# A change to a kernel

A Trainium2 kernel in raw Bass. Each change is traced through the code before it is run; then its result is given, and at the end why.

## The inputs

From the reference program:

~~~python
D_MODEL = 1024
BATCH = 1
SEQ = 1024
DEPTH = 1
GRID_W = 64
CTX_LEN = 256
MLA_HEADS = 8
QK_NOPE = 64
QK_ROPE = 32
V_HEAD = 64
Q_LORA = 384
KV_LORA = 256
Q_BLOCK = 128
ROPE_THETA = 10000.0
MLA_SCALE = (QK_NOPE + QK_ROPE) ** -0.5
M_HEADS = 4
M_DQK = 64
M_DV = 128
CHUNK = 128
N_EXPERTS = 32
TOP_K = 4
D_FF = 1024
SWIGLU_LIMIT = 7.0
SWIGLU_ALPHA = 1.702
MOE_BLOCK = 128
EPS = 1e-6
MLA_WIDTH = MLA_HEADS * V_HEAD
MLSTM_WIDTH = M_HEADS * M_DV
MIX_WIDTH = MLA_WIDTH + MLSTM_WIDTH
IN_SPLITS = (Q_LORA, KV_LORA, QK_ROPE, M_HEADS * M_DQK, M_HEADS * M_DQK, MLSTM_WIDTH, MLSTM_WIDTH, 4 * M_HEADS)
IN_WIDTH = sum(IN_SPLITS)
kernel_name = "hybrid_mla_mlstm_moe_dit_block"
_drawn_inputs = setup_inputs
def setup_inputs(seed: int = 0) -> dict:
    key = jax.random.key(seed)
    ks = jax.random.split(key, 24)
    L, D = DEPTH, D_MODEL
    nrm = lambda k, shape, scale: jax.random.normal(k, shape, jnp.float32) * scale
    gain = lambda k, shape: 1.0 + nrm(k, shape, 0.05)
    b_gates = (nrm(ks[9], (L, 4, M_HEADS), 0.3) + jnp.array([0.0, 3.0, 0.0, 3.0], jnp.float32)[None, :, None]).reshape(L, 4 * M_HEADS)
    return {
        "x": nrm(ks[0], (BATCH, SEQ, D), 1.0),
        "c": nrm(ks[1], (BATCH, D), 1.0),
        "ctx": nrm(ks[2], (BATCH, CTX_LEN, D), 1.0),
        "c_ctx": nrm(ks[3], (D,), 1.0),
        "w_mod": nrm(ks[4], (L, D, 6 * D), D ** -0.5),
        "b_mod": nrm(ks[5], (L, 6 * D), 0.01),
        "norm1_g": gain(ks[6], (L, D)),
        "w_in": nrm(ks[7], (L, D, IN_WIDTH), D ** -0.5),
        "b_gates": b_gates,
        "q_norm_g": gain(ks[8], (L, Q_LORA)),
        "w_uq": nrm(ks[10], (L, Q_LORA, MLA_HEADS * (QK_NOPE + QK_ROPE)), Q_LORA ** -0.5),
        "kv_norm_g": gain(ks[11], (L, KV_LORA)),
        "w_ukv": nrm(ks[12], (L, KV_LORA, MLA_HEADS * (QK_NOPE + V_HEAD)), KV_LORA ** -0.5),
        "m_norm_g": gain(ks[13], (L, MLSTM_WIDTH)),
        "w_out": nrm(ks[14], (L, MIX_WIDTH, D), MIX_WIDTH ** -0.5),
        "norm2_g": gain(ks[15], (L, D)),
        "router_w": nrm(ks[16], (L, D, N_EXPERTS), D ** -0.5),
        "router_b": nrm(ks[17], (L, N_EXPERTS), 0.01),
        "w_gu": nrm(ks[18], (L, N_EXPERTS, D, 2 * D_FF), D ** -0.5),
        "b_gu": nrm(ks[19], (L, N_EXPERTS, 2 * D_FF), 0.01),
        "w_down": nrm(ks[20], (L, N_EXPERTS, D_FF, D), D_FF ** -0.5),
        "b_down": nrm(ks[21], (L, N_EXPERTS, D), 0.01),
        "final_norm_g": gain(ks[22], (D,)),
    }
def setup_inputs(seed=0):
    import zlib
    import numpy as np
    out = dict(_drawn_inputs(seed))
    spreads = {}
    factors = {'q_norm_g': 6.347, 'router_b': 3.201, 'b_gu': 8.0, 'b_down': 8.0}
    for name, (base, spread) in spreads.items():
        noise = np.random.default_rng([zlib.crc32(name.encode()), seed]).standard_normal(out[name].shape)
        drawn = base * np.exp(spread * noise) if base else spread * noise
        out[name] = __import__('jax').numpy.asarray(drawn.astype(out[name].dtype))
    for name, factor in factors.items():
        out[name] = (out[name] * factor).astype(out[name].dtype)
    return out
~~~

## The kernel

This version passes the check below. Parts that the changes do not touch are left out, as marked.

~~~python
from contextlib import contextmanager
import numpy as np
import concourse.bass as bass
from concourse import mybir
F32 = mybir.dt.float32
F32R = mybir.dt.float32r
BF16 = mybir.dt.bfloat16
I32 = mybir.dt.int32
U32 = mybir.dt.uint32
ALU = mybir.AluOpType
ACT = mybir.ActivationFunctionType
AX = mybir.AxisListType
P = 128
D = 1024
KD = D // P
SEQ = 1024
CTX = 256
TX = SEQ // P
TC = CTX // P
NT = TC + TX
KEYS = SEQ + CTX
EPS = 1e-6
QL, KVL, NOPE, ROPE, VH, HEADS = 384, 256, 64, 32, 64, 8
MH, MQK, MV = 4, 64, 128
# ... lines 25 to 41 left out
    def sem(name):
        taken.append(nc.alloc_semaphore(f"{phase}_{name}"))
        return taken[-1]
# ... lines 45 to 47 left out
    def __init__(self, eng, sem, start=0):
        self.eng, self.sem, self.start, self.n = eng, sem, start, 0
# ... lines 50 to 65 left out
def phase_modulation(nc, a, m, PS):
    WIDE = 2 * D
    with semaphores(nc, "modulation") as sem:
# ... lines 69 to 73 left out
        s_v, s_vt, s_ld = sem("vec_rows_in"), sem("vec_rows_transposed"), sem("loads_done")
# ... lines 75 to 80 left out
        with nc.Block() as block:
# ... lines 82 to 91 left out
            def _(pool):
                pool.memset(m.csilu[:, :, :], 0.0)
                pool.memset(m.ident[:, :], 0.0).then_inc(s_id, 1)
# ... lines 95 to 98 left out
            def _(dve):
# ... lines 100 to 103 left out
                dve.sem_inc(s_col, 1)
# ... lines 105 to 123 left out
            def _(pe):
                pe.wait_ge(s_id, 2)
                pe.wait_ge(s_rows, 32)
                pe.transpose(PS[:, 2, 0:16], crow[:, :], m.ident[0:16, 0:16]).then_inc(s_ct, 1)
                pe.wait_ge(s_v, 6 * 16)
                pe.transpose(PS[:, 3, 0:N_COLS], vrows[:, :], m.ident[0:N_COLS, 0:N_COLS]).then_inc(s_vt, 1)
# ... lines 130 to 137 left out
                for q in range(4):
                    tr = pe.transpose(PS[:, 1, q * P:(q + 1) * P], mrows[:, q * P:(q + 1) * P], m.ident[:, :])
                tr.then_inc(s_t, 1)
            @block.scalar
            def _(act):
                bsrc = a["b_mod"][:, 0:WIDE].rearrange("l (r p) -> (l r) p", p=P)
                for x in range(2):
                    act.dma_start(vrows[16 * x:16 * x + 16, :], bsrc).then_inc(s_v, 16)
                for name, r in (("norm1_g", R_N1), ("q_norm_g", R_QN), ("kv_norm_g", R_KVN), ("m_norm_g", R_MN)):
                    src = a[name].rearrange("l (r p) -> (l r) p", p=P)
                    act.dma_start(vrows[r:r + src.shape[0], :], src).then_inc(s_v, 16)
# ... lines 149 to 153 left out
def phase_projection(nc, a, m, PS):
    with semaphores(nc, "projection") as sem:
# ... lines 156 to 161 left out
        s_qr, s_kr = sem("cq_rstd_ready"), sem("ckv_rstd_ready")
# ... lines 163 to 183 left out
        T = PS[:, 6:8, :].rearrange("p b n -> p (b n)")
# ... lines 185 to 198 left out
        with nc.Block() as block:
# ... lines 200 to 203 left out
            def _(sp):
# ... lines 205 to 208 left out
                def tile(t, j, kind):
                    if kind >= 2:
# ... lines 211 to 214 left out
                        sp.dma_start(wm[:, :, :], wm_src[:, :, bass.ds((t - TC) * 512 + M_G1, 512)]).then_inc(s_wm, 16)
# ... lines 216 to 234 left out
            def _(act):
# ... lines 236 to 254 left out
                act.sem_inc(s_mr, 1)
                x_stats(Chain(act, s_ca), 0, 0, 0)
                hx_copy(0, 0, 0)
                def tile(t, j, kind):
# ... lines 259 to 272 left out
                    if x:
                        act.wait_ge(s_mq, t - TC + 1)
                        act.activation(m.mqT[:, :, bass.ds((t - TC) * P, P)], PS[:, 5, 0:2 * P].rearrange("p (c n) -> p c n", c=2),
                                       ACT.Copy, scale=MQK ** -0.5).then_inc(s_emq, 1)
                        act.wait_ge(s_mr, t - TC + 1)
                        act.activation(mraw[:, :], PS[:, 5, 2 * P:3 * P], ACT.Copy).then_inc(s_mk, 1)
# ... lines 279 to 288 left out
                    act.activation(m.g16[:, t, :], PS[:, 4, 256:272], ACT.Copy).then_inc(s_e4, 1)
# ... lines 290 to 297 left out
            def _(dve):
# ... lines 299 to 313 left out
                for j in range(2):
                    dve.sem_inc(s_ms[j], 16)
                x_norm(0, 0, 0)
                hx_copy(0, 0, 0)
                def tile(t, j, kind):
# ... lines 319 to 324 left out
                    if x:
                        dve.wait_ge(s_qr, t - TC + 1)
                        dve.tensor_scalar(cqn[:, :], PS[:, 0, 0:QL], st[:, 5:6], None, ALU.mult)
                    dve.wait_ge(s_kr, t + 1)
# ... lines 329 to 354 left out
            def _(pe):
                def x_transposes(t, j, kind):
# ... lines 357 to 360 left out
                    for k in range(KD):
                        tr = pe.transpose(T[:, k * P:(k + 1) * P], xn[:, k * P:(k + 1) * P], m.ident[:, :])
                    tr.then_inc(s_xT, 1)
                pe.sem_inc(s_cTa, TC)
                pe.sem_inc(s_emq, 1)
                pe.sem_inc(s_mk, 1)
# ... lines 367 to 373 left out
                def tile(t, j, kind):
# ... lines 375 to 420 left out
                    pe.transpose(T[0:ROPE, 6 * P:7 * P], krn[:, :], m.ident[:, :]).then_inc(s_cT, 1)
                tiles(pe, tile)
def phase_mlstm(nc, a, m, PS):
    ROWS = 64
    with semaphores(nc, "mlstm") as sem:
# ... lines 426 to 436 left out
        items, end = m.run(m.W, [
# ... lines 438 to 443 left out
        items, end = m.run(m.R1, [
# ... lines 445 to 451 left out
        items, end = m.run(m.R1 + 32768 + 8 * KEYS, [
# ... lines 453 to 459 left out
        kwt, ptt, cst, qz, qw = (kwt0, kwt1), (ptt0, ptt1), (cst0, cst1), (qz0, qz1), (qw0, qw1)
# ... lines 461 to 467 left out
        with nc.Block() as block:
# ... lines 469 to 491 left out
            def _(act):
# ... lines 493 to 503 left out
                def k_copy(x, t, d):
                    act.wait_ge(s_num, x)
                    act.activation(mkc[d][:, :], m.mk[:, t, :], ACT.Copy).then_inc(s_mkc, 1)
# ... lines 507 to 520 left out
            def _(dve):
# ... lines 522 to 537 left out
                dve.sem_inc(s_fa, 1)
# ... lines 539 to 592 left out
                dve.sem_inc(s_qcd, 2)
                base = chain.n
                def weigh_k(n, t, d):
                    dve.wait_ge(s_u, n - 2) if not isinstance(n, int) or n > 2 else None
# ... lines 597 to 612 left out
                def prepare(i, d):
# ... lines 614 to 616 left out
                    for e in range(2):
                        ins = dve.tensor_copy(qz[d][64 * e:64 * e + 64, e:MH:2, :], m.mqT[64 * e:64 * e + 64, :, bass.ds((t - TC) * P, P)])
# ... lines 619 to 625 left out
                def latent(i, d, first, more=True):
# ... lines 627 to 631 left out
                    if more:
# ... lines 633 to 638 left out
                    c.done(dve.reciprocal(small[:, 2, :], small[:, 1, :]))
# ... lines 640 to 658 left out
            def _(pe):
                pe.sem_inc(s_num, 2)
                pe.sem_inc(s_pt, 1)
                pe.sem_inc(s_h, 1)
                pe.sem_inc(s_kt, 1)
                pe.sem_inc(s_e, 1)
                pe.sem_inc(s_qw, 1)
                pe.wait_ge(s_cst, 2)
                pe.wait_ge(s_pad, 1)
                for g, bank in ((gi, 0), (gf, 3)):
                    for t in range(NT):
                        tr = pe.transpose(PS[0:ROWS, bank + t // 4, (t % 4) * P:(t % 4 + 1) * P], g[:, t, :], m.ident[:, :])
                tr.then_inc(s_gT, 1)
                pe.wait_ge(s_exd, 4)
                for q, r in enumerate((ra, rwi, rem, rws)):
                    for t in range(NT):
                        x = q * NT + t
                        tr = pe.transpose(PS[:, x // 8, (x % 8) * ROWS:(x % 8 + 1) * ROWS], r[:, t * P:(t + 1) * P], m.ident[0:ROWS, 0:ROWS])
                tr.then_inc(s_qc, 1)
# ... lines 678 to 681 left out
                def products(n, t, d):
                    pe.wait_ge(s_kw, n)
                    if not isinstance(n, int) or n > 1:
                        pe.wait_ge(s_c, n - 1)
                    for h in range(MH):
                        mm = pe.matmul(PS[:, 4, (h // 2) * 256:(h // 2) * 256 + MV + 1], kwt[d][:, h, :], m.vaug[:, t, h, :],
                                       start=(h % 2 == 0), stop=(h % 2 == 1), skip_group_check=True)
# ... lines 689 to 692 left out
                def prepare(i, d):
# ... lines 694 to 697 left out
                    for c in range(2):
                        tr = pe.transpose(PS[:, 3, c * P:(c + 1) * P], mkc[d][:, c * P:(c + 1) * P], m.ident[:, :])
                    tr.then_inc(s_ktp, 1)
                    pe.wait_ge(s_e, x)
                    pe.wait_ge(s_qw, x)
                    for h in range(MH):
                        pe.matmul(PS[:, 1, h * P:(h + 1) * P], sel[:, 4 * d + h, :], rm[:, bass.ds(t * P, P)],
                                  start=(h == 0), stop=False, skip_group_check=True)
                    pe.matmul(PS[:, 1, :].rearrange("p (h n) -> p h n", h=MH), identb[:, :],
                              maskb[:, d, :].rearrange("p (o n) -> p o n", o=1).to_broadcast([P, MH, P]),
                              start=False, stop=True, skip_group_check=True)
                    for h in range(MH):
                        mm = pe.matmul(PS[:, 2, h * P:(h + 1) * P], sel[:, 4 * d + h, :], rwi[:, bass.ds(t * P, P)], start=True, stop=True)
                    mm.then_inc(s_mb, 1)
                def latent(i, d, more=True):
# ... lines 713 to 720 left out
                    if more:
# ... lines 722 to 726 left out
                    for h in range(MH):
                        pe.matmul(NUM[:, h, 0:MV + 1], qw[d][:, h, :], cst[d][:, h // 2, :], start=True, stop=False, skip_group_check=True)
                        mm = pe.matmul(NUM[:, h, 0:MV + 1], ptt[d][:, h, :], m.vaug[:, t, h, :], start=False, stop=True, skip_group_check=True)
# ... lines 730 to 732 left out
                    for d in range(2):
                        latent(i, d)
                latent(NT - 1, 0)
                latent(NT - 1, 1, False)
def phase_attention(nc, a, m, PS):
    DQ = NOPE + ROPE
# ... lines 739 to 745 stand in the diff
        s_rot, s_kr = sem("rotated_weights_ready"), sem("shared_keys_and_ones_ready")
        s_krh, s_krl = sem("shared_keys_hi"), sem("shared_keys_lo")
        s_kp, s_qp, s_vp = sem("k_projected"), sem("q_projected"), sem("v_projected")
# ... lines 749 to 755 stand in the diff
        base = m.W + 4 * TX * MH * MV
        items, end = m.run(base, [
            ("attn", [P, TX, HEADS * VH], F32), ("qTh0", [DQ + 1, SEQ], F32R), ("qTh1", [DQ + 1, SEQ], F32R),
# ... lines 759 to 767 stand in the diff
        (probT, vall), at_end = m.run(end, [("probT", [P, NT, HALF], F32), ("vall", [P, NT, HEADS, VH + 1], F32)])
        assert at_end <= 229344
        wv = m.at("wv", [P, KVL // P, HEADS, VH], F32, end)
        assert end + 4 * KVL // P * HEADS * VH <= m.R1 + 32768
        (v0, v1), _ = m.run(m.after_w_out, [("v0", [P, NT, VH + 1], F32), ("v1", [P, NT, VH + 1], F32)])
        qTh, qTl, kTh, kTl, v, wqh, wkh = (qTh0, qTh1), (qTl0, qTl1), (kTh0, kTh1), (kTl0, kTl1), (v0, v1), (wq0, wq1), (wk0, wk1)
        uq = a["w_uq"].rearrange("l (k p) (h n) -> p (l k) h n", p=P, n=DQ)
# ... lines 775 to 780 stand in the diff
                for j in range(2):
                    body(2 * i + (j + 1), 1 - j, True)
            body(HEADS - 3, 1, True)
            body(HEADS - 2, 0, True)
            body(HEADS - 1, 1, False)
# ... lines 786 to 793 stand in the diff
                load(0, 0)
                for k in range(KVL // P):
                    sp.dma_start(wv[:, k, :, :], ukv[:, k, :, NOPE:]).then_inc(s_wv, 16)
                load(1, 1)
                sp.dma_start(m.w_out[:, :, :], a["w_out"].rearrange("l (k p) n -> p (l k) n", p=P)).then_inc(s_wo, 16)
# ... lines 799 to 808 stand in the diff
                    act.activation(kTh[j][0:NOPE, :], flat[0:NOPE, 0:KEYS], ACT.Copy).then_inc(s_kh, 1)
                def head_v(h, j):
                    act.activation(v[j].rearrange("p t (o n) -> p t o n", o=1), vall[:, :, bass.ds(h, 1), :], ACT.Copy).then_inc(s_vh, 1)
# ... lines 812 to 820 stand in the diff
                    act.wait_ge(s_gl, h + 1)
                    act.activation(msv[:, 1, :], msln[:, :], ACT.Exp, scale=-0.5).then_inc(s_gr, 1)
                def exps(h, lo, hi):
# ... lines 824 to 852 stand in the diff
                def swap(h, j):
                    dve.wait_ge(s_w[j], 16 * (h - j) + 32)
                    dve.tensor_copy(wqh[j][:, :, DQ:DQ + 16], wqh[j][:, :, DQ - 16:DQ])
                    dve.tensor_copy(wqh[j][:, :, DQ + 16:P], wqh[j][:, :, NOPE:NOPE + 16]).then_inc(s_rot, 1)
                def k_lo(h, j):
                    dve.wait_ge(s_kh, h + 1)
                    dve.tensor_tensor(kTl[j][0:NOPE, :], flat[0:NOPE, 0:KEYS], kTh[j][0:NOPE, :].bitcast(F32), ALU.subtract).then_inc(s_kl, 1)
                def q_rope(h):
                    dve.wait_ge(s_qp, h + 1)
                    for c in range(2):
                        cols = slice(512 * c, 512 * c + 512)
                        dve.tensor_scalar(qraw[0:NOPE, cols], PS[0:NOPE, S0 + c, :], SCALE, None, ALU.mult)
                        dve.tensor_tensor(qraw[NOPE:DQ, cols], PS[NOPE:DQ, S0 + c, :], cst[NOPE:DQ, cols], ALU.mult)
                        dve.tensor_tensor(rtmp[NOPE:DQ, :], PS[96:128, S0 + c, :], cst[96:128, cols], ALU.mult).then_inc(s_qc, 1)
                        dve.wait_ge(s_qc, 4 * h + (2 * c + 1))
                        ins = dve.tensor_tensor(qraw[NOPE:DQ, cols], qraw[NOPE:DQ, cols], rtmp[NOPE:DQ, :], ALU.add)
                        ins.then_inc(s_qc, 1)
                        dve.wait_ge(s_qc, 4 * h + (2 * c + 2))
                    dve.sem_inc(s_qr, 1)
                def q_lo(h, j):
                    dve.wait_ge(s_qh, h + 1)
                    dve.tensor_tensor(qTl[j][0:DQ, :], qraw[:, :], qTh[j][0:DQ, :].bitcast(F32), ALU.subtract).then_inc(s_ql, 1)
                def maxima(h, lo, hi):
# ... lines 876 to 895 stand in the diff
                def mixer_square(h):
                    c, x, o = Chain(dve, s_gc, 10 * h), row_tile(m.hsum, h), row_tile(m.og, h)
                    dve.tensor_tensor(rtmp[:, :], x, x, ALU.mult).then_inc(s_gc, 1)
                    dve.tensor_scalar(o, o, 1.0, None, ALU.add).then_inc(s_gc, 1)
                    dve.wait_ge(s_gc, 10 * h + 2)
                    c.n = 2
                    c.done(dve.tensor_reduce(msv[:, 2, :], rtmp[:, :].rearrange("p (h n) -> p h n", h=MH), AX.X, ALU.add))
                    dve.tensor_scalar(msv[:, 0, :], msv[:, 2, :], 1.0 / MV, EPS, ALU.mult, ALU.add).then_inc(s_gv, 1)
                    dve.reciprocal(o, o).then_inc(s_gc, 1)
                def mixer_gate(h):
                    c, x, o = Chain(dve, s_gc, 10 * h + 4), row_tile(m.hsum, h), row_tile(m.og, h)
                    v, r, tmp = msv[:, 0, :], msv[:, 1, :], msv[:, 3, :]
                    dve.wait_ge(s_gr, h + 1)
                    c.done(dve.tensor_tensor(tmp, r, r, ALU.mult))
                    c.done(dve.tensor_tensor(tmp, tmp, v, ALU.mult))
                    c.done(dve.tensor_scalar(tmp, tmp, -0.5, 1.5, ALU.mult, ALU.add))
                    c.done(dve.tensor_tensor(r, r, tmp, ALU.mult))
# ... lines 913 to 918 stand in the diff
                dve.wait_ge(s_krh, 1)
                for kl, kh in zip(kTl, kTh):
# ... lines 921 to 976 stand in the diff
                    for k in range(KVL // P):
                        mm = pe.matmul(PS[:, T0 + t % 3, :], m.ckvT[:, k, t * P:(t + 1) * P], wv[:, k, :, :],
                                       start=(k == 0), stop=(k == KVL // P - 1))
                    mm.then_inc(s_vp, 1)
# ... lines 981 to 998 stand in the diff
                        mm = pe.matmul(PS[:, T0 + n % 3, :], k[j][:, t * P:(t + 1) * P], x[j][:, q], start=(i == 0), stop=(i == 2))
                    mm.then_inc(s_st, 1)
                def weigh(h, j, half, t):
                    if t == 0:
# ... lines 1003 to 1054 stand in the diff
        s_bi, s_rw, s_bp = sem("expert_biases_in"), sem("router_weights_in"), sem("expert_bias_parts")
        s_x = [sem("x_in0"), sem("x_in1")]
        s_cd = sem("out_chain_dve")
        s_tc, s_tca, s_tcd = sem("catT_in_psum"), sem("catT_lo_kept"), sem("catT_hi_kept")
        s_mm, s_x2 = sem("mixed_projected"), sem("residual_ready")
        s_ssq, s_xv, s_xr = sem("x2_square_sum"), sem("x2_variance"), sem("x2_rstd_raw")
# ... lines 1061 to 1064 left out
        items, end = m.run(m.after_w_out, [
# ... lines 1066 to 1068 left out
        g1bc, s2bc, sh2bc, n2bc, rw = items
        assert end <= m.W
        items, end = m.run(m.W + 8 * TX * MH * MV, [
# ... lines 1072 to 1075 left out
        catT0, catT1, x0, x1, x20, x21, h20, h21, h2T, junk, xst = items
# ... lines 1077 to 1086 left out
        with nc.Block() as block:
# ... lines 1088 to 1114 left out
            def _(pool):
                c = Chain(pool, s_bp)
                pool.wait_ge(s_bi, 96)
                for lo in range(0, 2 * FF + D, BC):
                    cols = slice(lo, lo + BC)
# ... lines 1120 to 1127 left out
            def _(act):
                act.preload_act_table_set("natural_log_exp_and_others")
                def keep(t, j):
                    act.wait_ge(s_tc, t + 1)
                    act.activation(catT[j][:, 0:4, :], PS[:, 6, :].rearrange("p (k n) -> p k n", k=4), ACT.Copy).then_inc(s_tca, 1)
                def h2t(t):
                    act.wait_ge(s_th, t + 1)
                    act.activation(h2T[:, 0:4, :], PS[:, 4, :].rearrange("p (k n) -> p k n", k=4), ACT.Copy).then_inc(s_tha, 1)
# ... lines 1136 to 1200 left out
            def _(pe):
                def cat_transposes(t):
# ... lines 1203 to 1205 left out
                    for k in range(KD):
                        half = (m.attn, m.hsum)[k // 4]
                        tr = pe.transpose(PS[:, 6 + k // 4, (k % 4) * P:(k % 4 + 1) * P], half[:, t, (k % 4) * P:(k % 4 + 1) * P], m.ident[:, :])
                    tr.then_inc(s_tc, 1)
# ... lines 1210 to 1213 left out
                def h2_transposes(t, j):
# ... lines 1215 to 1217 left out
                    for k in range(KD):
                        tr = pe.transpose(PS[:, 4 + k // 4, (k % 4) * P:(k % 4 + 1) * P], h2[j][:, k * P:(k + 1) * P], m.ident[:, :])
                    tr.then_inc(s_th, 1)
# ... lines 1221 to 1243 left out
NW = 12
# ... lines 1245 to 1260 left out
def phase_route(nc, a, m, PS):
    TK = TX * TOPK
    with semaphores(nc, "route") as sem:
# ... lines 1264 to 1266 left out
        s_pair, s_tab = sem("pair_codes_ready"), sem("tables_in_psum")
        m.expert_w, after_w, m.load_weights = expert_weights(a, m)
        items, end = m.run(after_w, [
# ... lines 1270 to 1286 left out
        with nc.Block() as block:
# ... lines 1288 to 1299 left out
            def _(pe):
# ... lines 1301 to 1306 left out
                mm.then_inc(s_tab, 1)
            @block.vector
            def _(dve):
# ... lines 1310 to 1365 left out
                dve.sem_inc(s_pair, 1)
# ... lines 1367 to 1376 left out
                dve.wait_ge(s_tab, 1)
# ... lines 1378 to 1382 left out
def phase_experts(nc, a, m, PS):
    H = FF // 2
    SLOTS = 4
# ... lines 1386 to 1390 left out
    with semaphores(nc, "experts") as sem:
# ... lines 1392 to 1399 left out
        items, end = m.run(SB0 + 4608 + NW * 8192, [(f"wh{c}", [P, 2048], F32R) for c in range(SLOTS)] + [(f"wl{c}", [P, 2048], F32R) for c in range(SLOTS)]
# ... lines 1401 to 1419 left out
        with nc.Block() as block:
            @block.sync
            def _(sp):
                sp.dma_start(g2bc[:, :], a["mod"][0:1, M_G2:M_G2 + D].to_broadcast([P, D])).then_inc(s_gb, 16)
                for c in range(NW):
                    sp.sem_inc(s_w[c], 32 if c < 8 else 16)
# ... lines 1426 to 1432 left out
            def _(pool):
                n = count(pool)
                def gather():
                    pool.indirect_dma_start(out=xg[:, :], out_offset=None, in_=a["h2"],
                                            in_offset=bass.IndirectOffsetOnAxis(ap=idxg[:, 0:1], axis=0)).then_inc(s_xg, 16)
                pool.sem_inc(s_yf, 1)
# ... lines 1439 to 1441 left out
                with pool.Fori(0, n) as i:
                    pool.wait_ge(s_tp, 4 * i + 2)
                    pool.tensor_copy(idxg[:, :], m.tokens[:, bass.ds(i + 1, 1)]).then_inc(s_pc, 1)
                    pool.tensor_copy(idxs[:, :], m.tokens[:, bass.ds(i, 1)]).then_inc(s_pc, 1)
                    pool.wait_ge(s_pc, 2 * i + 3)
                    pool.sem_inc(s_step, 1)
                    gather()
                    pool.wait_ge(s_y, i + 2)
                    pool.sem_inc(s_step, 1)
# ... lines 1451 to 1453 left out
                    pool.sem_inc(s_yf, 1)
# ... lines 1455 to 1531 left out
            def _(act):
                n = count(act)
                act.preload_act_table_set("silu_and_others")
                def keep(dst, half, which, scale=1.0):
                    act.wait_ge(s_tp, which)
                    act.activation(dst[0][:, 4 * half:4 * half + 4, :], bank4(half), ACT.Copy, scale=scale).then_inc(s_eh, 1)
                def split(c, e, used):
# ... lines 1539 to 1542 left out
                    act.activation(wh[c % SLOTS][:, :], w[c][:, :], ACT.Copy).then_inc(s_hi, 1)
# ... lines 1544 to 1577 left out
            def _(dve):
# ... lines 1579 to 1587 left out
                dve.sem_inc(s_y, 1)
# ... lines 1589 to 1594 left out
                with dve.Fori(0, n) as i:
# ... lines 1596 to 1618 left out
                    dve.tensor_copy(sel[:, :], m.esel[:, bass.ds(i + 1, 1)].to_broadcast([96, P])).then_inc(s_sel, 1)
# ... lines 1620 to 1632 left out
def phase_final(nc, a, m, PS):
    with semaphores(nc, "final") as sem:
        s_in, s_g, s_out = [sem(f"rows_in{g}") for g in range(4)], sem("final_gain_in"), [sem(f"out_stored{g}") for g in range(4)]
        s_ss, s_v, s_r, s_cd, s_o = sem("square_sum"), sem("variance"), sem("rstd_raw"), sem("final_chain"), sem("out_ready")
        s_ln = sem("log_ready")
        items, end = m.run(SB0 + 4608, [
            ("rows", [P, TX, D], F32), ("outs", [P, TX, D], F32), ("fgain", [P, D], F32), ("sqj", [P, D], F32),
            ("ss", [P, TX], F32), ("var", [P, TX], F32), ("rs", [P, TX], F32), ("rt", [P, TX], F32), ("lg", [P, TX], F32)])
        rows, outs, fgain, sqj, ss, var, rs, rt, lg = items
        NG = 4
        W = TX // NG
        src = a["acc"][0:SEQ, :].rearrange("(g t p) d -> g p t d", p=P, t=W)
        dst = a["out"].rearrange("b (g t p) d -> (b g) p t d", p=P, t=W)
        with nc.Block() as block:
            @block.sync
            def _(sp):
                for g in range(NG):
                    sp.dma_start(rows[:, W * g:W * g + W, :], src[g]).then_inc(s_in[g], 16)
                sp.dma_start(fgain[:, :], a["final_norm_g"].unsqueeze(0).to_broadcast([P, D])).then_inc(s_g, 16)
                for g in range(NG):
                    sp.wait_ge(s_o, W * (g + 1))
                    sp.dma_start(dst[g], outs[:, W * g:W * g + W, :]).then_inc(s_out[g], 16)
# ... lines 1655 to 1657 left out
            def _(act):
# ... lines 1659 to 1664 left out
                def rstd(g):
                    cols = slice(W * g, W * g + W)
                    act.wait_ge(s_v, g + 1)
# ... lines 1668 to 1674 left out
            def _(dve):
                chain = Chain(dve, s_cd)
                for g in range(NG):
                    cols = slice(W * g, W * g + W)
                    dve.wait_ge(s_ss, W * (g + 1))
                    dve.tensor_scalar(var[:, cols], ss[:, cols], 1.0 / D, EPS, ALU.mult, ALU.add).then_inc(s_v, 1)
# ... lines 1681 to 1687 left out
                    for t in range(W * g, W * g + W):
                        dve.scalar_tensor_tensor(out=outs[:, t, :], in0=rows[:, t, :], scalar=rs[:, t:t + 1], in1=fgain[:, :],
                                                 op0=ALU.mult, op1=ALU.mult).then_inc(s_o, 1)
SB0 = 16512
def build_program(nc, a, last=9):
# ... lines 1693 to 1696 left out
    a["h2"] = nc.dram_tensor("h2_dram", (SEQ + P, D), F32).ap()
    (m.ident, m.cols, m.s1x, m.s1c, m.csilu, m.eps, m.bgates, m.cs_tab, m.sn_tab), end = m.run(SB0, [
        ("ident", [P, P], F32), ("cols", [P, N_COLS], F32), ("s1x", [P, KD], F32), ("s1c", [P, KD], F32),
        ("csilu", [P, KD, 32], F32), ("eps", [P, 1], F32), ("bgates", [P, 16], F32),
        ("cs_tab", [P, NT, ROPE], F32), ("sn_tab", [P, NT, ROPE], F32)])
    assert end <= SB0 + 4608
    (m.og, m.vaug, m.mk, m.mqT, m.cqT, m.ckvT, m.g16), end = m.run(SB0 + 4608, [
        ("og", [P, TX, MH * MV], F32), ("vaug", [P, NT, MH, MV + 1], F32), ("mk", [P, NT, MH * MQK], F32),
        ("mqT", [P, 2, SEQ], F32), ("cqT", [P, QL // P, SEQ], F32), ("ckvT", [P, KVL // P, KEYS], F32),
        ("g16", [P, NT, 4 * MH], F32)])
# ... lines 1707 to 1709 left out
    with nc.psum_tensor("PS", [P, 8, 512], F32) as PS:
# ... lines 1711 to 1754 left out
~~~

## The check

Each version is built for the chip and then run in the instruction-level simulator with its race detector on. The run must end, and the outputs must be finite and agree with the reference within bounds. A version can fail by a data race, a semaphore race, a deadlock, NaN or inf, wrong values, a read of memory that it has not written, or a refusal by the build. The simulator fills memory that was never written with NaN and refuses most reads of bytes that still belong to an earlier tile. The race detector takes semaphore waits and drains, with what follows from them, as order. Queue order serves between TensorE's matmuls and transposes, except in the row-tile case below; on another engine it does not order a compute instruction's write after an earlier compute instruction's read, whatever the distance. It also counts as data races, when nothing orders them, two engines on one PSUM bank and 32-partition quadrant, reads included; two matmuls from different row tiles of one tiling mode into one bank and quadrant; and two Pool instructions in which different Q7 cores both read or both write the same 16 partitions, the cores being counted from each operand's start partition. A wait on an engine's compute instruction covers its earlier compute instructions. Most reads of SBUF or PSUM bytes last written under another tensor's name are refused, padding included.

## Change 1, to the kernel above

~~~diff
--- before.py
+++ after.py
@@ -739,7 +739,7 @@
     NQ = SEQ // P
     HALF = SEQ // 2
     NST = 2 * NT
-    S0, T0, O0 = 0, 3, 6
+    S0, T0, O0, R0 = 0, 3, 6, 7
     with semaphores(nc, "attention") as sem:
         s_w = [sem("head_weights_in0"), sem("head_weights_in1")]
         s_tab, s_wo, s_wv, s_vh = sem("rope_tables_in"), sem("w_out_in"), sem("v_weights_in"), sem("head_v_ready")
@@ -749,7 +749,6 @@
         s_kh, s_kl, s_v = sem("k_hi_kept"), sem("k_lo_kept"), sem("v_kept")
         s_qr, s_qh, s_ql, s_qc = sem("q_roped"), sem("q_hi_ready"), sem("q_lo_ready"), sem("rope_chain")
         s_s, s_mx, s_nt, s_nh, s_nl = sem("scores_done"), sem("max_ready"), sem("max_transposed"), sem("max_hi"), sem("max_lo")
-        s_ov, s_ot = sem("values_kept"), sem("values_transposed")
         s_gv, s_gl, s_gr, s_gc = sem("mlstm_mean_square"), sem("mlstm_log"), sem("mlstm_rstd_raw"), sem("mlstm_gate_chain")
         s_st, s_ex, s_pv, s_rc, s_o = sem("key_scores_done"), sem("exps_ready"), sem("pv_done"), sem("sum_inverted"), sem("attention_written")
         (m.w_out,), m.after_w_out = m.run(SB0 + 4608 + 4 * TX * MH * MV, [("w_out", [P, KD, D], F32)])
@@ -759,9 +758,9 @@
             ("qTl0", [DQ + 1, SEQ], F32R), ("qTl1", [DQ + 1, SEQ], F32R), ("kTl1", [DQ + 1, KEYS], F32R),
             ("wqh0", [P, QL // P, P], F32), ("wqh1", [P, QL // P, P], F32),
             ("wkh0", [P, KVL // P, NOPE], F32), ("wkh1", [P, KVL // P, NOPE], F32),
-            ("negmax", [P, NQ], F32), ("rinv", [P, 2, NQ // 2], F32), ("oT", [VH + 1, HALF], F32), ("cst", [P, SEQ], F32), ("qraw", [DQ, SEQ], F32), ("rtmp", [P, HALF], F32),
+            ("negmax", [P, NQ], F32), ("rinv", [P, 2, NQ // 2], F32), ("cst", [P, SEQ], F32), ("qraw", [DQ, SEQ], F32), ("rtmp", [P, HALF], F32),
             ("msv", [P, 4, MH], F32), ("msln", [P, MH], F32)])
-        m.attn, qTh0, qTh1, qTl0, qTl1, kTl1, wq0, wq1, wk0, wk1, negmax, rinv, oT, cst, qraw, rtmp, msv, msln = items
+        m.attn, qTh0, qTh1, qTl0, qTl1, kTl1, wq0, wq1, wk0, wk1, negmax, rinv, cst, qraw, rtmp, msv, msln = items
         assert end <= m.R1
         (kTh0, kTh1, kTl0), end = m.run(m.R1, [
             ("kTh0", [DQ + 1, KEYS], F32R), ("kTh1", [DQ + 1, KEYS], F32R), ("kTl0", [DQ + 1, KEYS], F32R)])
@@ -775,6 +774,7 @@
         ukv = a["w_ukv"].rearrange("l (k p) (h n) -> p (l k) h n", p=P, n=NOPE + VH)
         CH = ((0, 512), (512, 512), (1024, 256))
         flat = PS[:, S0:S0 + 3, :].rearrange("p b n -> p (b n)")
+        outs = PS[:, O0, 0:NQ // 2 * (VH + 1)].rearrange("p (t n) -> p t n", n=VH + 1)
         def heads(eng, body):
             body(0, 0, True)
             with eng.Fori(0, HEADS // 2 - 2) as i:
@@ -786,8 +786,6 @@
         with nc.Block() as block:
             @block.sync
             def _(sp):
-                sp.dma_start(cst[NOPE:DQ, :], a["cs_tabT"]).then_inc(s_tab, 16)
-                sp.dma_start(cst[96:128, :], a["sn_tabT"]).then_inc(s_tab, 16)
                 def load(h, j):
                     sp.dma_start(wqh[j][:, :, 0:DQ], uq[:, :, h, :]).then_inc(s_w[j], 16)
                     sp.dma_start(wkh[j][:, :, :], ukv[:, :, h, 0:NOPE]).then_inc(s_w[j], 16)
@@ -799,10 +797,13 @@
                 with sp.Fori(1, HEADS // 2) as i:
                     for j in range(2):
                         sp.wait_ge(s_qp, 2 * i + j - 1)
+                        sp.wait_ge(s_kp, 2 * i + j - 1)
                         load(2 * i + j, j)
                 sp.wait_ge(s_wo, 16)
             @block.scalar
             def _(act):
+                act.dma_start(cst[NOPE:DQ, :], a["cs_tabT"]).then_inc(s_tab, 16)
+                act.dma_start(cst[96:128, :], a["sn_tabT"]).then_inc(s_tab, 16)
                 act.preload_act_table_set("natural_log_exp_and_others")
                 def k_hi(h, j):
                     act.wait_ge(s_kp, h + 1)
@@ -812,9 +813,9 @@
                 def q_hi(h, j):
                     act.wait_ge(s_qr, h + 1)
                     act.activation(qTh[j][0:DQ, :], qraw[:, :], ACT.Copy).then_inc(s_qh, 1)
-                def max_hi(h, j):
-                    act.wait_ge(s_nt, h + 1)
-                    act.activation(qTh[j][DQ:DQ + 1, :], flat[DQ:DQ + 1, 0:SEQ], ACT.Copy).then_inc(s_nh, 1)
+                def max_hi(h, j, half):
+                    act.wait_ge(s_nt, 2 * h + (half + 1))
+                    act.activation(qTh[j][DQ:DQ + 1, half * HALF:(half + 1) * HALF], PS[DQ:DQ + 1, R0, :], ACT.Copy).then_inc(s_nh, 1)
                 def mixer_rstd(h):
                     act.wait_ge(s_gv, h + 1)
                     act.activation(msln[:, :], msv[:, 0, :], ACT.Ln).then_inc(s_gl, 1)
@@ -824,29 +825,37 @@
                     for n in range(lo, hi):
                         act.wait_ge(s_st, h * NST + (n + 1))
                         act.activation(probT[:, n % NT, :], PS[:, T0 + n % 3, :], ACT.Exp).then_inc(s_ex, 1)
+                def v_copies(lo, hi):
+                    for t in range(lo, hi):
+                        act.wait_ge(s_vp, t + 1)
+                        act.activation(vall[:, t, :, 0:VH], PS[:, T0 + t % 3, :].rearrange("p (h n) -> p h n", h=HEADS), ACT.Copy).then_inc(s_v, 1)
                 for kh in kTh:
                     ins = act.activation(kh[NOPE:DQ, :], m.kT0[NOPE:DQ, :], ACT.Copy)
                 ins.then_inc(s_krh, 1)
+                act.wait_ge(s_kr, 1)
+                v_copies(0, 3)
+                q_hi(0, 0)
                 k_hi(0, 0)
-                for t in range(NT):
-                    act.wait_ge(s_vp, t + 1)
-                    act.activation(vall[:, t, :, 0:VH], PS[:, T0 + t % 3, :].rearrange("p (h n) -> p h n", h=HEADS), ACT.Copy).then_inc(s_v, 1)
-                q_hi(0, 0)
+                v_copies(3, NT)
                 act.wait_ge(s_v, NT)
-                act.wait_ge(s_kr, 1)
                 head_v(0, 0)
-                max_hi(0, 0)
+                max_hi(0, 0, 0)
+                max_hi(0, 0, 1)
                 def body(h, j, more):
+                    exps(h, 0, 8)
                     if more:
+                        q_hi(h + 1, 1 - j)
                         k_hi(h + 1, 1 - j)
-                    exps(h, 0, NT)
+                    exps(h, 8, NT)
                     mixer_rstd(h)
                     if more:
-                        q_hi(h + 1, 1 - j)
                         head_v(h + 1, 1 - j)
-                    exps(h, NT, NST)
+                    exps(h, NT, NT + 7)
                     if more:
-                        max_hi(h + 1, 1 - j)
+                        max_hi(h + 1, 1 - j, 0)
+                    exps(h, NT + 7, NST)
+                    if more:
+                        max_hi(h + 1, 1 - j, 1)
                 heads(act, body)
             @block.vector
             def _(dve):
@@ -876,20 +885,17 @@
                     for u in range(lo, hi):
                         dve.wait_ge(s_s, h * NQ + (u + 1))
                         dve.tensor_reduce(negmax[:, u:u + 1], flat[:, 0:KEYS], AX.X, ALU.max, negate=True).then_inc(s_mx, 1)
-                def max_lo(h, j):
-                    dve.wait_ge(s_nh, h + 1)
-                    dve.tensor_tensor(qTl[j][DQ:DQ + 1, :], flat[DQ:DQ + 1, 0:SEQ], qTh[j][DQ:DQ + 1, :].bitcast(F32),
+                def max_lo(h, j, half):
+                    dve.wait_ge(s_nh, 2 * h + (half + 1))
+                    q = slice(half * HALF, (half + 1) * HALF)
+                    dve.tensor_tensor(qTl[j][DQ:DQ + 1, q], PS[DQ:DQ + 1, R0, :], qTh[j][DQ:DQ + 1, q].bitcast(F32),
                                       ALU.subtract).then_inc(s_nl, 1)
-                def values_out(h, half):
+                def output(h, half):
                     dve.wait_ge(s_pv, 2 * h + (half + 1))
-                    dve.tensor_copy(oT[:, :], PS[0:VH + 1, O0, :]).then_inc(s_ov, 1)
-                def output(h, half):
-                    dve.wait_ge(s_ot, 2 * h + (half + 1))
-                    o = PS[:, O0, 0:NQ // 2 * (VH + 1)].rearrange("p (t n) -> p t n", n=VH + 1)
-                    dve.reciprocal(rinv[:, half, :].unsqueeze(2), o[:, :, VH:VH + 1]).then_inc(s_rc, 1)
+                    dve.reciprocal(rinv[:, half, :].unsqueeze(2), outs[:, :, VH:VH + 1]).then_inc(s_rc, 1)
                     dve.wait_ge(s_rc, 2 * h + (half + 1))
                     t = half * NQ // 2
-                    dve.tensor_tensor(m.attn[:, t:t + NQ // 2, bass.ds(h * VH, VH)], o[:, :, 0:VH],
+                    dve.tensor_tensor(m.attn[:, t:t + NQ // 2, bass.ds(h * VH, VH)], outs[:, :, 0:VH],
                                       rinv[:, half, :].unsqueeze(2).to_broadcast([P, NQ // 2, VH]), ALU.mult).then_inc(s_o, 1)
                 def row_tile(tile, t):
                     return tile[:, bass.ds(t, 1), :].rearrange("p t n -> p (t n)")
@@ -913,6 +919,8 @@
                     x3 = x.rearrange("p (h n) -> p h n", h=MH)
                     c.done(dve.tensor_tensor(x3, x3, r.rearrange("p (h o) -> p h o", o=1).to_broadcast([P, MH, MV]), ALU.mult))
                     c.done(dve.tensor_tensor(x, x, o, ALU.mult))
+                dve.sem_inc(s_o, 1)
+                swap(0, 0)
                 for k in range(2):
                     dve.memset(kTh[k][DQ:DQ + 1, :].bitcast(F32), 1.0)
                     dve.memset(kTl[k][DQ:DQ + 1, :].bitcast(F32), 0.0)
@@ -921,56 +929,57 @@
                     dve.tensor_tensor(kl[NOPE:DQ, :], m.kT0[NOPE:DQ, :], kh[NOPE:DQ, :].bitcast(F32), ALU.subtract).then_inc(s_krl, 1)
                 dve.wait_ge(s_krl, 2)
                 dve.memset(vall[:, :, :, VH:VH + 1], 1.0).then_inc(s_kr, 1)
-                dve.sem_inc(s_o, 1)
-                swap(0, 0)
-                k_lo(0, 0)
                 dve.wait_ge(s_tab, 32)
                 q_rope(0)
+                k_lo(0, 0)
                 swap(1, 1)
-                maxima(0, 0, NQ)
+                maxima(0, 0, 2)
                 q_lo(0, 0)
-                max_lo(0, 0)
+                maxima(0, 2, 6)
+                max_lo(0, 0, 0)
+                maxima(0, 6, NQ)
                 def body(h, j, more):
-                    if more:
-                        k_lo(h + 1, 1 - j)
+                    max_lo(h, j, 1)
                     if not (isinstance(h, int) and h == 0):
                         output(h - 1, 1)
-                    mixer_square(h)
                     if more:
                         q_rope(h + 1)
                     if more and not (isinstance(h, int) and h + 2 == HEADS):
                         swap(h + 2, j)
+                    mixer_square(h)
                     if more:
+                        k_lo(h + 1, 1 - j)
                         maxima(h + 1, 0, 3)
-                    values_out(h, 0)
+                    output(h, 0)
                     if more:
                         maxima(h + 1, 3, 4)
-                    output(h, 0)
-                    if more:
-                        maxima(h + 1, 4, NQ)
                         q_lo(h + 1, 1 - j)
+                        maxima(h + 1, 4, 6)
+                        max_lo(h + 1, 1 - j, 0)
+                        maxima(h + 1, 6, 7)
                     mixer_gate(h)
                     if more:
-                        max_lo(h + 1, 1 - j)
-                    values_out(h, 1)
+                        maxima(h + 1, 7, NQ)
                 heads(dve, body)
                 output(HEADS - 1, 1)
             @block.tensor
             def _(pe):
+                def project_q(h, j):
+                    pe.wait_ge(s_rot, h + 1)
+                    if not (isinstance(h, int) and h == 0):
+                        pe.wait_ge(s_mx, h * NQ)
+                    for c in range(2):
+                        for k in range(QL // P):
+                            mm = pe.matmul(PS[:, S0 + c, :], wqh[j][:, k, :], m.cqT[:, k, 512 * c:512 * c + 512],
+                                           start=(k == 0), stop=(k == QL // P - 1))
+                    mm.then_inc(s_qp, 1)
                 def project_k(h, j):
-                    pe.wait_ge(s_rot, h + 1)
+                    pe.wait_ge(s_qr, h + 1)
                     for c, (lo, w) in enumerate(CH):
                         for k in range(KVL // P):
                             mm = pe.matmul(PS[0:NOPE, S0 + c, 0:w], wkh[j][:, k, :], m.ckvT[:, k, lo:lo + w],
                                            start=(k == 0), stop=(k == KVL // P - 1))
                     mm.then_inc(s_kp, 1)
-                def project_q(h, j):
-                    pe.wait_ge(s_kl, h + 1)
-                    for c in range(2):
-                        for k in range(QL // P):
-                            mm = pe.matmul(PS[:, S0 + c, :], wqh[j][:, k, :], m.cqT[:, k, 512 * c:512 * c + 512],
-                                           start=(k == 0), stop=(k == QL // P - 1))
-                    mm.then_inc(s_qp, 1)
                 def project_v(t):
                     if t >= 3:
                         pe.wait_ge(s_v, t - 2)
@@ -981,18 +990,26 @@
                 def scores(h, j, u):
                     if u == 0:
                         pe.wait_ge(s_qh, h + 1)
+                        pe.wait_ge(s_kl, h + 1)
                     else:
                         pe.wait_ge(s_mx, h * NQ + u)
                     for c, (lo, w) in enumerate(CH):
                         mm = pe.matmul(PS[:, S0 + c, 0:w], qTh[j][0:DQ, u * P:(u + 1) * P], kTh[j][0:DQ, lo:lo + w], start=True, stop=True)
                     mm.then_inc(s_s, 1)
-                def max_rows(h):
-                    pe.wait_ge(s_mx, h * NQ + NQ)
-                    for u in range(NQ):
-                        tr = pe.matmul(flat[DQ:DQ + 1, u * P:(u + 1) * P], negmax[:, u:u + 1], m.ident[:, :], start=True, stop=True)
+                def max_rows(h, half):
+                    pe.wait_ge(s_mx, h * NQ + NQ // 2 * (half + 1))
+                    if half == 1 or not (isinstance(h, int) and h == 0):
+                        pe.wait_ge(s_nl, 2 * h + half)
+                    for q in range(NQ // 2):
+                        u = NQ // 2 * half + q
+                        tr = pe.matmul(PS[DQ:DQ + 1, R0, q * P:(q + 1) * P], negmax[:, u:u + 1], m.ident[:, :], start=True, stop=True)
                     tr.then_inc(s_nt, 1)
                 def key_scores(h, j, n):
                     t, q = n % NT, slice(n // NT * HALF, (n // NT + 1) * HALF)
+                    if n == 0:
+                        pe.wait_ge(s_ql, h + 1)
+                    if t == 0:
+                        pe.wait_ge(s_nl, 2 * h + (n // NT + 1))
                     if n >= 3:
                         pe.wait_ge(s_ex, h * NST + (n - 2))
                     for i, (k, x) in enumerate(((kTh, qTh), (kTl, qTh), (kTh, qTl))):
@@ -1003,52 +1020,50 @@
                         pe.wait_ge(s_o, 2 * h + (half + 1))
                         pe.wait_ge(s_vh, h + 1)
                     pe.wait_ge(s_ex, h * NST + (NT * half + t + 1))
-                    mm = pe.matmul(PS[0:VH + 1, O0, :], v[j][:, t, :], probT[:, t, :], start=(t == 0), stop=(t == NT - 1))
+                    for q in range(NQ // 2):
+                        mm = pe.matmul(outs[:, q, :], probT[:, t, q * P:(q + 1) * P], v[j][:, t, :],
+                                       start=(t == 0 and q == 0), stop=(t == NT - 1 and q == NQ // 2 - 1), skip_group_check=True)
                     if t == NT - 1:
                         mm.then_inc(s_pv, 1)
-                def output_rows(h, half):
-                    pe.wait_ge(s_ov, 2 * h + (half + 1))
-                    for q in range(NQ // 2):
-                        tr = pe.transpose(PS[:, O0, q * (VH + 1):(q + 1) * (VH + 1)], oT[:, q * P:(q + 1) * P], m.ident[0:VH + 1, 0:VH + 1])
-                    tr.then_inc(s_ot, 1)
-                pe.wait_ge(s_kr, 1)
-                project_k(0, 0)
                 project_q(0, 0)
                 pe.wait_ge(s_wv, 16 * KVL // P)
-                for t in range(NT):
+                for t in range(3):
                     project_v(t)
+                project_k(0, 0)
+                project_v(3)
+                project_v(4)
+                pe.wait_ge(s_kr, 1)
                 for u in range(NQ):
                     scores(0, 0, u)
-                max_rows(0)
+                    if u < NT - 5:
+                        project_v(u + 5)
+                    if u == 5:
+                        max_rows(0, 0)
+                max_rows(0, 1)
                 pe.wait_ge(s_v, NT)
                 def body(h, j, more):
-                    pe.wait_ge(s_ql, h + 1)
-                    pe.wait_ge(s_nl, h + 1)
+                    if more:
+                        project_q(h + 1, 1 - j)
+                    for n in range(8):
+                        key_scores(h, j, n)
                     if more:
                         project_k(h + 1, 1 - j)
-                    if not (isinstance(h, int) and h == 0):
-                        output_rows(h - 1, 1)
-                    for n in range(NT // 2):
-                        key_scores(h, j, n)
-                    if more:
-                        project_q(h + 1, 1 - j)
-                    for n in range(NT // 2, NT):
+                    for n in range(8, NT):
                         key_scores(h, j, n)
                     todo = [(0, t) for t in range(NT)] + [(None, n) for n in range(NT, NST)] + [(1, t) for t in range(NT)]
-                    before = {4: 0, 6: 1, 8: 2, 10: 3, 13: 4, 16: 5, 19: 6, 21: 7}
+                    slot = {3: 0, 7: 1, 10: 2, 13: 3, 16: 4, 18: 5, 21: 6, 25: 7}
                     for n, (half, which) in enumerate(todo):
-                        if more and n in before:
-                            scores(h + 1, 1 - j, before[n])
-                        if n == 13:
-                            output_rows(h, 0)
-                        if more and n == 25:
-                            max_rows(h + 1)
+                        if more and n in slot:
+                            scores(h + 1, 1 - j, slot[n])
+                        if more and n == 17:
+                            max_rows(h + 1, 0)
                         if half is None:
                             key_scores(h, j, which)
                         else:
                             weigh(h, j, half, which)
+                    if more:
+                        max_rows(h + 1, 1)
                 heads(pe, body)
-                output_rows(HEADS - 1, 1)
 def phase_output(nc, a, m, PS):
     with semaphores(nc, "output") as sem:
         s_bc, s_pad = sem("row_vectors_in"), sem("padding_rows_stored")
~~~

### Trace

1. Diff hunks, in order.
 - Bank constant R0 = 7 is added beside S0 = 0, T0 = 3, O0 = 6; `s_ov` and `s_ot` go.
 - `oT` (2048 bytes) goes, so `cst`, `qraw`, `rtmp`, `msv`, `msln` move down.
 - `outs` is a [128, 4, 65] view of bank 6.
 - The `cst` loads move from SP to ACT; SP's reload also waits on `s_kp`.
 - ACT: `max_hi` goes by half and reads bank 7; V copies, `q_hi`, `k_hi` are reordered.
 - DVE: `max_lo` goes by half; `output` waits on `s_pv`; `mixer_square`, `k_lo`, `q_rope`, `q_lo` move.
 - PE: `project_q` precedes `project_k`; `max_rows` goes by half; `weigh` makes [128, 65] outputs directly; the slot table is new.

2. Space and names. Everything after `rinv` only shrinks, and kTh at `m.R1` stays put. Could `m.kT0` have stood under the old `oT`, now overwritten early by `cst`? It holds KEYS = 1280 floats, 5120 bytes, against 2048, and its neighbours were already loaded or written early. It cannot fit there. `wv` still lies under `probT`; exps write `probT` after `s_st`, which follows every `project_v` on PE.

3. `weigh`. lhsT is `probT[:, t, q*P:(q+1)*P]` (K=128, M=128), rhs `v[j][:, t, :]` (N=65), so out is [128, 65]; 4·65 = 260 columns, inside bank 6. Do four groups in one bank destroy each other? `start=(t == 0 and q == 0)` clears once for all four quadrants. By the Trainium skill's PSUM page, later writes without `first_mm` overwrite where the bit is clear and add where set. q=1..3 at t=0 overwrite disjoint columns, then t=1..9 add. Correct sums, and `skip_group_check=True` is the form `products` uses. The last matmul (t=9, q=3) increments `s_pv`, covering the others.

4. Bank 6 reuse. `output(h, half)` waits `s_pv` 2h+half+1, reads with DVE, increments `s_o`. `weigh` at t=0 waits `s_o` 2h+half+1; with the initial `sem_inc` that is output(h−1,1) for half 0 and output(h,0) for half 1. `rinv[:, half]` is rewritten only after a later `s_pv`, hence after `s_o`. `tensor_tensor` has one PSUM input.

5. Bank 7. `max_rows` writes row 96, 4×128 columns. (0,0) needs `s_mx` 4; (h,0) needs `s_nl` 2h, the previous head's second `max_lo`; (h,1) needs 2h+1. `max_lo` waits `s_nh` 2h+half+1, so ACT has read before DVE reads, and both precede the next PE write. `negmax` column 0 of head h+1 is written after `s_s`, which follows `max_rows(h,1)` on PE.

6. Row 96 of q. `max_hi(h,1)` and `max_lo(h,1)` write columns 512..1023 while key scores 0..9 read 0..511. `key_scores` at t=0 waits `s_nl` 2h+1, then 2h+2 at n=10. `scores` reads rows 0:96 only. Disjoint or ordered.

7. Banks 0–2, head h+1. `project_q` waits `s_mx` 8(h+1): all maxima of head h are read. `q_rope` waits `s_qp`; `project_k` waits `s_qr`, issued after DVE waits `s_qc` to its last add. `k_hi` waits `s_kp`, `k_lo` waits `s_kh`, `scores` u=0 waits `s_kl`. ACT and DVE never read there together.

8. Same-engine reuse on DVE. Does `q_rope(h+1)` overwrite `qraw` while `q_lo(h)` reads? `q_lo(h)` precedes maxima of head h (index 2 on for head 0, index 4 on later), and `s_mx` 8(h+1) → `project_q` → `s_qp` → `q_rope` orders it. ACT's read is covered by `q_lo`'s `s_qh` wait. `rtmp`: `mixer_square(h)` now follows `q_rope(h+1)`, which ends with `dve.wait_ge(s_qc, 4 * h + (2 * c + 2))` in its own h; the reduce's read goes through `c.done`, as the `Chain` helper's use elsewhere shows, though its body is left out. `msv` is ordered by the gate chain.

9. Slot reuse in SBUF. `q_hi` and `k_hi` for h+1 follow `exps(h, 0, 8)`, so `s_st` of head h shows `key_scores(h-1)` done, and key_scores n=0 waited `s_ql`. `q_lo` follows `s_qh`; `k_lo` follows `s_kh`. `head_v` writes v[1-j] after head h−1's weigh. `exps` n=10 rewrites probT slot 0 after key_scores 10, which PE issues after all of half 0's weigh.

10. Weights. Load of head 2 waits `s_qp` 1 and `s_kp` 1, so both readers of slot 0 are finished; `s_w[0]` goes 32 → 64, and swap(2) waits 64. `s_tab` 32 counts both ACT-queue transfers in full.

11. Prologue for deadlock. DVE swap(0) → PE project_q(0); ACT's K copies → `s_krh` → DVE `s_krl` 2 → `s_kr`; q_rope(0) → `s_qr` 1 → project_k(0). project_v(3) waits `s_v` 1, supplied by v_copies(0,3). ACT then q_hi, k_hi, v_copies(3,10). scores 0 needs `s_kl` 1; project_v(5..9) follow scores 0..4. At u=5 max_rows(0,0) needs `s_mx` 4; DVE's maxima up to 6 need scores 5, already issued. max_hi(0,0,0) → max_lo → maxima 6,7 → max_rows(0,1) with `s_mx` 8, `s_nl` 1. No cycle. T banks are free for key scores through `pe.wait_ge(s_v, NT)`.

12. Body, middle head. project_k needs `s_qr`; DVE reaches `q_rope` after max_lo(h,1) and output(h−1,1), both satisfied by the previous body. Items 3, 7, 10 issue scores 0, 1, 2; DVE then passes output(h,0), whose `s_pv` comes at item 9. Item 13 gives scores 3, item 16 scores 4. Item 17's max_rows needs `s_mx`+4 and `s_nl` 2(h+1), available. ACT's max_hi after exps 16 gets `s_nt`; item 18 gives scores 5, enough for maxima 5 and max_lo; item 21 needs +6, item 25 +7. mixer_gate needs `s_gr` from ACT before exps 10. Final max_rows needs +8, and maxima 7 waits on nothing unissued.

13. Ends. Body 6 skips swap(8); body 7 keeps max_lo(7,1), output(7,0), the mixer and all exps; the trailing output waits `s_pv` 16. The compute counters are each incremented by one engine in order, so no wait on them has rival increments. Every removed `s_ov`/`s_ot` wait belonged to a removed copy.

14. Weighing. No race, cycle or stale read was found. The riskiest new access is the four-group accumulation in bank 6, closed by the single `start=(t == 0 and q == 0)` and `s_o`; next is `rtmp` after `q_rope`, closed by its final `s_qc` wait. The forecast is a pass.

Verdict before the run: it passes the check (chance of passing: 87 in 100).

### Result

The version passed the check. It also gave the right result on a Trainium2 chip.

## Why change 1 passed

A near version failed with a data race:

~~~text
RaceCondition: Single-core race (core 0)
WRITE(vall_2934) without proper synchronization with prior op READ(kT0_66) which is DVE instruction #504, but this WRITE is only synchronized with DVE instructions through #498.
Prior Instruction I-3470 : DVE TensorTensor out=[dt.float32r@kTl1_2918_set+81920:[[1280, 32], [1, 1280]]] in=[dt.float32@kT0_66_set+81920:[[1280, 32], [1, 1280]], dt.float32@kTh1_2931_set+81920:[[1280, 32], [1, 1280]]] op=AluOpType.subtract  update:S[attention_shared_keys_lo]++1
[cut]
~~~

From that version to this one:

~~~diff
--- before.py
+++ after.py
@@ -833,4 +833,5 @@
                     ins = act.activation(kh[NOPE:DQ, :], m.kT0[NOPE:DQ, :], ACT.Copy)
                 ins.then_inc(s_krh, 1)
+                act.wait_ge(s_kr, 1)
                 v_copies(0, 3)
                 q_hi(0, 0)
@@ -838,5 +839,4 @@
                 v_copies(3, NT)
                 act.wait_ge(s_v, NT)
-                act.wait_ge(s_kr, 1)
                 head_v(0, 0)
                 max_hi(0, 0, 0)
~~~

The fragile place is the new prologue. The near version's message shows that `vall` reuses bytes that DVE still reads as `m.kT0`: it names a `WRITE(vall_2934)` against `READ(kT0_66)` by I-3470, the `kTl1` subtract. The layout of `kT0` is not printed.

In the kernel before the change, ACT's V copies followed `k_hi(0, 0)`. That waits on `project_k(0, 0)`, and PE issued it only after `pe.wait_ge(s_kr, 1)`. The change lets `project_q(0, 0)` and the first `project_v` calls run before PE's `s_kr` wait, so `s_vp` no longer implies that DVE is done with `kT0`. The near version had ACT's `s_kr` wait only after both `v_copies` calls. Its ACT knew DVE only through #498, likely through the early `swap(0, 0)`, while the read is #504.

Here `act.wait_ge(s_kr, 1)` stands before `v_copies(0, 3)`. DVE raises `s_kr` on the `vall` memset, after `dve.wait_ge(s_krl, 2)`, so both subtracts are complete. ACT's own earlier reads of `kT0` are covered through `s_krh`. The deciding rule, from the check's statement and the message, is that a write over another engine's read needs a semaphore chain covering that read.

The trace in hindsight. The forecast was right. Steps 3 to 12 carried it, but the most fragile order was never tested: step 2 asked about `m.kT0` only under the old `oT`, and step 11 traced `s_kr` without ACT's wait on it or `vall` over `kT0`.

Step 13 is false: "Every removed `s_ov`/`s_ot` wait belonged to a removed copy". The `s_ot` wait stood in `output`, which remains and now waits `s_pv`; the `s_ov` wait stood in PE's `output_rows`, which held transposes.

Step 2's claim about the neighbours of `kT0` and step 8's reliance on the body of `Chain` rested on left-out lines. The pass settles in the simulator the four-group accumulation, bank 7 and the slot order.

To carry over. When a prologue is reordered so that a consumer no longer follows an old wait, check that each early write into reused bytes still has a semaphore chain from the last read under the former name, here `vall` after the reads of `m.kT0`.
